# A change to a kernel

A Trainium2 kernel in raw Bass. Each change is traced through the code before it is run; then its result is given, and at the end why.

## The inputs

From the reference program:

~~~python
D_MODEL = 1024
BATCH = 1
SEQ = 256
DEPTH = 2
CTX_LEN = 256
GRID_W = 64
FOURIER_WIDTH = D_MODEL // 4
FOURIER_GROUPS = 4
FOURIER_GROUP_DIM = FOURIER_WIDTH // FOURIER_GROUPS
POOL_WINDOWS = (2, 4, 8, 16)
POOL_WIDTH = D_MODEL // 4
POOL_GROUP_DIM = POOL_WIDTH // len(POOL_WINDOWS)
HEAD_DIM = 64
Q_WIDTH = D_MODEL // 2
N_HEADS = Q_WIDTH // HEAD_DIM
N_KV_HEADS = N_HEADS // 4
GQA_GROUP = N_HEADS // N_KV_HEADS
KV_WIDTH = N_KV_HEADS * HEAD_DIM
ROPE_THETA = 10000.0
ROPE_AX_FREQS = HEAD_DIM // 4
Q_BLOCK = 128
N_BRANCHES = 3
OFF_P = FOURIER_WIDTH
OFF_Q = OFF_P + POOL_WIDTH
OFF_K = OFF_Q + Q_WIDTH
OFF_V = OFF_K + KV_WIDTH
OFF_G = OFF_V + KV_WIDTH
IN_COLS = OFF_G + N_BRANCHES * D_MODEL
PEER_HEADS = 8
PEER_KEYS = 128
PEER_EXPERTS = PEER_KEYS * PEER_KEYS
PEER_TOPK = 16
PEER_KEY_DIM = 128
PEER_QDIM = 2 * PEER_KEY_DIM
PEER_CHUNK = 128
EPS = 1e-6
MIX_WIDTH = 2 * D_MODEL
BLOCK = 128
SWA_HEADS = (MIX_WIDTH // 4) // HEAD_DIM
SWA_WINDOW = 128
def setup_inputs(seed=0):
    out = dict(first_inputs(seed))
    for name, value in second_inputs(seed + 1).items():
        if name != "x":
            out[name + "_2"] = value
    return out
def setup_inputs(seed=0):
    import zlib
    import numpy as np
    out = dict(_drawn_inputs(seed))
    spreads = {}
    factors = {'ctx': 2.732,
     'norm_mix': 4.743,
     'pool_scale': 6.209,
     'q_norm': 8.0,
     'k_norm': 8.0,
     'norm_ffn': 3.415,
     'swa_sinks_2': 8.0,
     'ssm_norm_w_2': 3.658,
     'norm_xq_w_2': 8.0,
     'norm_mem_w_2': 8.0}
    for name, (base, spread) in spreads.items():
        noise = np.random.default_rng([zlib.crc32(name.encode()), seed]).standard_normal(out[name].shape)
        drawn = base * np.exp(spread * noise) if base else spread * noise
        out[name] = jnp.asarray(drawn.astype(out[name].dtype))
    for name, factor in factors.items():
        out[name] = (out[name] * factor).astype(out[name].dtype)
    return out
~~~

## The kernel

This version passes the check below. Parts that the changes do not touch are left out, as marked.

~~~python
from contextlib import ExitStack
from itertools import islice
import numpy as np
import concourse.bass as bass
from concourse import mybir
from concourse.alu_op_type import AluOpType as ALU
ACT = mybir.ActivationFunctionType
F32 = mybir.dt.float32
U32 = mybir.dt.uint32
I32 = mybir.dt.int32
AX = mybir.AxisListType.X
P = 128
DM = 1024
# ... lines 14 to 21 left out
TOPK = 16
PEER_HEADS = 8
PICKS = PEER_HEADS * TOPK
CANDIDATES = 4 * 16 + 12 * 4
EXPERTS = 128 * 128
ROWS = 10
DIAGS = 8
# ... lines 29 to 31 left out
ADA_FIRST, ADA_BLOCKS = 4, 12
# ... lines 33 to 38 left out
        self.sem = nc.alloc_semaphore(name)
# ... lines 40 to 87 left out
def build_kernel(nc, io, out):
    ctx = ExitStack()
    def area(name, cols, dt=F32):
        return nc.alloc_sbuf_tensor(name, [P, cols], dt)[:, :]
    ring = area("ring", 2 * SLOT)
    stream = area("stream", 4 * DM).rearrange("p (t d) -> p t d", t=4)
# ... lines 94 to 114 left out
    psum = nc.alloc_psum_tensor("psum", [P, 8, 512], F32)
# ... lines 116 to 120 left out
    step_v, step_a = signal("step_v"), signal("step_a")
# ... lines 122 to 129 left out
    rows_used = signal("rows_used")
    pe_rows = signal("pe_rows")
    asked, answered = signal("asked"), signal("answered")
    diag_ready = signal("diag_ready")
# ... lines 134 to 141 left out
    def chain(eng, step, ins):
        ins.then_inc(*step.one())
        eng.wait_ge(*step.now())
# ... lines 145 to 152 left out
    def merge_jobs(part):
        jobs = [(cb, br) for cb in range(2) for br in range(3)]
        if part in ("first", "last"):
            return [(cb, br, True, True) for cb, br in jobs if (br == 2) == (part == "last")]
        if part == "kept":
            return [(cb, br, True, False) for cb, br in jobs if br == 2]
        if part == "late":
            return [(cb, br, False, True) for cb, br in jobs if br == 2]
        return [(cb, br, True, part == "all" or br < 2) for cb, br in jobs]
# ... lines 162 to 169 left out
    def plan_merge(l, part):
        for cb, br, gates, branches in merge_jobs(part):
# ... lines 172 to 190 left out
        for b in range(3):
            plan_block(("conv", l, b), w, W2_TOKEN_COLS + 512 * b, W2_TOKEN_COLS + 512 * b + 512)
        plan_block(("dt", l), w, W2_COLS - 16, W2_COLS)
        for b in W2_FIRST + W2_REST + W2_LAST:
            plan_block(("w_in2", l, b), w, 512 * b, min(512 * b + 512, W2_TOKEN_COLS))
        for half in range(2):
            for b in range(2):
                plan_block(("w_out2", l, b, half), io["w_out_2"][l][1024 * half:1024 * half + 1024, :],
                           512 * b, 512 * b + 512)
        plan_memory(l, ("w_mq_2", "w_mo_2"))
    def plan_memory(l, names):
        for name in names:
            for b in range(2):
                plan_block((name, l, b), io[name][l], 512 * b, 512 * b + 512)
    plan_ada()
    for _ in range(2):
        plan_w_in(0)
        if not guest_loads:
            plan_merge(0, "early")
            plan_merge(0, "late")
        else:
            n0 = len(plan)
            plan_merge(0, "first")
            branches_beside(n0, 0)
            plan_merge(0, "last")
        plan_out(0)
        if not guest_loads:
            first_guest = len(plan)
            guest_loads.add(first_guest)
    plan_w_in(1)
    n0 = len(plan)
    plan_merge(1, "first")
    branches_beside(n0, 1)
    plan_merge(1, "kept")
    guest_loads.update(range(first_guest, len(plan)))
    after_gathers = [(len(plan), 2)]
    plan_block(("w_in_kv", 1), io["w_in"][1], 1024, 1280)
    plan_merge(1, "late")
    plan_out(1)
    first_guest = len(plan)
    for l in range(DEPTH):
        plan_memory(l, ("w_mk_2", "w_mv_2"))
    guest_loads.update(range(first_guest, len(plan)))
    after_gathers.append((len(plan), 3))
    plan_second(0)
    plan_second(1)
    used = []
    landing = []
    slot_of = []
    last_user = []
    turn = 0
    in_slot = [None] * (RING + 2)
    for n_load, (_, _, load_parts) in enumerate(plan):
        if n_load in beside_ring:
            slot = beside_ring[n_load][0]
        else:
            turn = (turn + 1) % (2 if n_load in guest_loads else RING)
            slot = turn
        slot_of.append(slot)
        last_user.append(in_slot[slot])
        in_slot[slot] = n_load
        landed[slot].one(16 * len(load_parts))
        landing.append(landed[slot].now())
    memory_kv = nc.dram_tensor("memory_kv", (DEPTH, P, 2, 2048), F32).ap()
    gathers_done = [0]
    issued = [0]
    def gathers_ahead(n):
        return max([count for first, count in after_gathers if n >= first], default=0)
    def slot_view(n):
        key, cols, parts = plan[n]
        k = parts[0][2].shape[1]
        place = beside_ring[n][1] if n in beside_ring else lent if slot_of[n] == 2 else ring[:, slot_of[n] * SLOT:(slot_of[n] + 1) * SLOT]
        return place[:, 0:k * cols].rearrange("p (k n) -> p k n", k=k)
    def issue_loads(sp, small=iter(()), each=4):
        while issued[0] < len(plan):
            n = issued[0]
            before = last_user[n]
            if before is not None and before >= len(used):
                return
            if slot_of[n] == 2 and gathers_ahead(n):
                if gathers_done[0] < gathers_ahead(n):
                    return
                sp.wait_ge(rows_used.sem, gathers_ahead(n) * 4 * PICKS)
                sp.wait_ge(pe_rows.sem, gathers_ahead(n) * 2 * PICKS)
            if n in beside_ring and beside_ring[n][3]:
                if beside_ring[n][2] not in lifted_free:
                    return
                sp.wait_ge(*lifted_free[beside_ring[n][2]])
            if before is not None:
                sp.wait_ge(*used[before])
            for p0, np_, src in plan[n][2]:
                sp.dma_start(slot_view(n)[p0:p0 + np_, :, :], src).then_inc(landed[slot_of[n]].sem, 16)
            issued[0] += 1
            for _ in range(each):
                next(small, None)
    def take(pe, key):
        n = len(used)
        assert plan[n][0] == key, (plan[n][0], key)
        pe.wait_ge(*landing[n])
        return slot_view(n)
    def release(signal_=None):
        used.append((signal_ or products).now())
    gather_count = [0]
    host = [None]
    def banks():
        return 6 if host[0] else 8
    def hosted():
        return host[0] and host[0].block
    def run_vector(vector, dve):
        for us in vector(dve) or ():
            us, n = us if isinstance(us, tuple) else (us, None)
            if host[0]:
                host[0].advance(dve, us)
                if n is not None:
                    host[0].mark(n)
    def whole(body):
        def run(eng):
            for _ in body(eng) or ():
                pass
        return run
    def run_stage(tensor=None, vector=None, scalar=None, sync=None):
        if hosted():
            return run_guest(host[0], tensor, vector, scalar, sync)
        if host[0]:
            return run_with_sums(host[0], tensor, vector, scalar, sync)
        with nc.Block(no_gpsimd_drain=True) as block:
            if tensor:
                block.tensor(whole(tensor))
            if vector:
                @block.vector
                def _(dve):
                    run_vector(vector, dve)
            if scalar:
                block.scalar(whole(scalar))
            @block.sync
            def _(sp):
                if sync:
                    sync(sp)
                issue_loads(sp)
    def run_with_sums(work, tensor, vector, scalar, sync):
        work.marks = [(0, work.row)]
        with nc.Block(no_gpsimd_drain=True) as block:
            @block.vector
            def _(dve):
                while work.row < work.target:
                    work.vector_sums(dve)
                if vector:
                    products.watch = work.mark
                    run_vector(vector, dve)
                    products.watch = None
            @block.tensor
            def _(pe):
                work.tensor_sums(pe, max(work.marks[0][1], work.target))
                for n in (tensor(pe) or () if tensor else ()):
                    work.tensor_sums(pe, work.rows_before(n) - (12 if work.row_pe < 8 else 4))
            @block.scalar
            def _(act):
                work.scalar_sums(act, work.target)
                for n in (scalar(act) or () if scalar else ()):
                    work.scalar_sums(act, work.rows_before(n))
                work.scalar_sums(act, work.row)
            @block.gpsimd
            def _(pool):
                work.pool_sums(pool)
            @block.sync
            def _(sp):
                if sync:
# ... lines 358 to 393 left out
    def setup_stage():
# ... lines 395 to 401 left out
        heights = [sum(n for _, n in pack) for pack in packs]
# ... lines 403 to 462 left out
    def load_inputs(sp):
        for t in range(2):
            sp.dma_start(stream[:, t, :], io["x"][0, t * P:t * P + P, :]).then_inc(*loaded.one(16))
            sp.dma_start(stream[:, 2 + t, :], io["ctx"][0, t * P:t * P + P, :]).then_inc(*loaded.one(16))
# ... lines 467 to 501 left out
    def gate_row(which, s):
        return gate_rows[:, (2 * which + s) * DM:(2 * which + s + 1) * DM]
# ... lines 504 to 510 left out
    def make_gain(dve, l, which, ns):
        m, name = ((1, "norm_mix"), (4, "norm_ffn"))[which]
        g = columns[:, where[name][0] + 8 * l:where[name][0] + 8 * l + 8]
        chain(dve, step_v, dve.scalar_tensor_tensor(
            out=gains[which][:, :, 0:ns], in0=mods_v[:, 8 * m:8 * m + 8, 0:ns], scalar=1.0,
# ... lines 516 to 552 left out
    class ModulationSums:
# ... lines 554 to 565 left out
        def firsts(self, row):
            return 8 * sum(n == 2 for n in self.width[:row // 8]) + (row % 8 if row < self.count and self.width[row // 8] == 2 else 0)
# ... lines 568 to 598 left out
        def vector_sums(self, dve):
            i, k = divmod(self.row, 8)
            if self.width[i] == 2:
                if k % 4 == 0:
                    self.await_load(dve, self.row)
                acc, w = self.partial(i, 0), self.weights(self.row)
                if k == 0:
                    self.await_place(dve, i)
                    dve.tensor_scalar(acc, w, cond[:, k, 0:1], None, ALU.mult).then_inc(self.first_steps.sem, 1)
                else:
                    dve.wait_ge(self.first_steps.sem, self.firsts(self.row))
                    dve.scalar_tensor_tensor(out=acc, in0=w, scalar=cond[:, k, 0:1], in1=acc, op0=ALU.mult, op1=ALU.add)\
# ... lines 611 to 626 left out
        def pool_sums(self, pool):
            while self.row_pool <= self.row:
# ... lines 629 to 633 left out
                if k:
# ... lines 635 to 637 left out
                    acc = self.partial(i, self.width[i] - 1)
                    pool.tensor_tensor(out=acc, in0=self.weights(self.row_pool), in1=acc, op=ALU.add)\
# ... lines 640 to 663 left out
    def gates_of(gate_list, row0=0):
# ... lines 665 to 677 left out
        def scalar(act):
            for q in range(len(gate_list) // 4):
                act.wait_ge(*products.at(4 * q + 4))
                w, s, k = gate_list[4 * q]
                act.copy(gate_row(w, s)[:, P * k:P * k + 512], psum[:, q, :]).then_inc(*read_a.one())
# ... lines 683 to 685 left out
    def rest_of_modulation(sums):
        open_stage()
        tensor, gates, scalar = gates_of(gate_entries(0, range(2)))
        def vector(dve):
            dve.wait_ge(sums.summed.sem, ADA_BLOCKS - ADA_FIRST)
# ... lines 691 to 696 left out
    def keep_second_modulation(dve, sums):
        dve.wait_ge(sums.summed.sem, len(sums.blocks))
# ... lines 699 to 702 left out
    def add_rest_of_second(dve, sums, j0, j1, count):
        dve.wait_ge(sums.summed.sem, count)
        raw = psum[:, 7, 0:96].rearrange("p (j s) -> p j s", s=2)
        chain(dve, step_v, dve.tensor_tensor(out=mods_v[:, j0:j1, 0:1], in0=raw[:, j0:j1, 0:1],
                                             in1=ada_bias(1, j0, j1, 1), op=ALU.add))
    def rest_of_second(sums, j0, j1, count):
        open_stage()
        def vector(dve):
            add_rest_of_second(dve, sums, j0, j1, count)
# ... lines 712 to 725 left out
    def first_gain(which, k, s):
        return norm_cols[:, 16 * which + 2 * k + s:16 * which + 2 * k + s + 1]
    def first_shift(which, k, s):
        j = (0 if which == 0 else 3) * 8 + k
        return mods[:, 2 * j + s:2 * j + s + 1]
    def inverse_root(dve, dst, sums, scratch, count):
        w = dst.shape[1]
        v, y, t = (scratch[:, w * i:w * i + w] for i in range(3))
        chain(dve, step_v, dve.tensor_scalar(v, sums, 1.0 / count, NORM_EPS, ALU.mult, ALU.add))
# ... lines 735 to 741 left out
    def norm_stage(tiles, gain, shift, place=None, sync=None):
        open_stage()
        n, nb = len(tiles), banks()
        def scalar(act):
            for i, t in enumerate(tiles):
                act.activation(mixed_v[:, t, :], stream[:, t, :], ACT.Square,
# ... lines 748 to 756 left out
        def vector(dve):
            for i0 in range(0, n, 2):
# ... lines 759 to 762 left out
                for t in tiles[i0:i0 + 2]:
                    dve.tensor_scalar(mixed_v[:, t, :], stream[:, t, :], stats[:, 16 + t:17 + t], None,
# ... lines 765 to 826 left out
    def raw_turn_stage(gain, sync=None):
        open_stage()
        def tensor(pe):
            for g in range(4):
                for q in range(4):
                    k = 4 * (g % 2) + q
                    mm = pe.transpose(psum[:, g, q * P:q * P + P], stream[:, g // 2, k * P:k * P + P], ident)
# ... lines 834 to 842 left out
        def scalar(act):
            for t in range(2):
                act.activation(mixed_v[:, t, :], stream[:, t, :], ACT.Square,
# ... lines 846 to 869 left out
    def linear_stage(jobs, beside=None, sync=None, ahead=None):
# ... lines 871 to 888 left out
        def tensor(pe):
            g = 0
            for job in jobs:
# ... lines 892 to 901 left out
                k_total = sum(w.shape[1] for w in weights)
                k0 = 0
                for j, w in enumerate(weights):
                    pe.wait_ge(*landing[len(used)])
                    for q, it in enumerate(items):
# ... lines 907 to 914 left out
                        for kk in range(w.shape[1]):
                            k, cols = k0 + kk, w.shape[2]
                            if kind == "rows":
                                mm = pe.matmul(psum[:, b % nb, 0:cols], lhs(k, it), w[:, kk, :],
# ... lines 919 to 932 left out
        def vector(dve):
# ... lines 934 to 938 left out
            for g, (job, it, e) in enumerate(groups):
# ... lines 940 to 945 left out
                if isinstance(dst, tuple):
                    how, gate, c0 = dst
                    x = stream[:, it, c0:c0 + 512]
# ... lines 949 to 1108 left out
    def attention_stage(units, temps, wide, filler=()):
# ... lines 1110 to 1112 left out
        pieces = sum(len(tiles) for _, tiles, _, _ in filler) * KD
# ... lines 1114 to 1131 left out
        def empty(act):
            g = 0
            for key, tiles, _, store in filler:
                for t in tiles:
                    act.wait_ge(*filled.at(g + 1))
                    store(act, t, psum[:, 6 + g % 2, :]).then_inc(*emptied.one())
# ... lines 1138 to 1277 left out
    def merge_stage(l, s, part="all", place=None, beside=None):
# ... lines 1279 to 1281 left out
        jobs = merge_jobs(part)
# ... lines 1283 to 1331 left out
        def vector(dve):
            others = beside(dve) if beside else iter(())
            for q, ((cb, br, gates, branches), t) in enumerate(units):
# ... lines 1335 to 1350 left out
                acc = mixed_v[:, t, 512 * cb:512 * cb + 512]
                dst = acc if br == 0 else tmp
# ... lines 1353 to 1359 left out
                if br:
                    chain(dve, step_v, dve.tensor_tensor(out=acc, in0=acc, in1=tmp, op=ALU.add))
# ... lines 1362 to 1373 left out
    picks_u = area("picks_u", 4 * PICKS, U32).rearrange("p (t j) -> p t j", t=4)
    probs_g = area("probs_g", 4 * PICKS).rearrange("p (t j) -> p t j", t=4)
# ... lines 1376 to 1467 left out
    def sixteen(dve, searches):
        last = [None] * len(searches)
        for part in range(5):
            for i, (values, indices, src) in enumerate(searches):
                if last[i]:
                    dve.wait_ge(*last[i])
                span = slice(0, 8) if part < 3 else slice(8, 16)
                if part in (0, 3):
                    ins = dve.max(values[:, span], src)
                elif part in (1, 4):
# ... lines 1478 to 1484 left out
        both = search_area(t)[:, 0:2 * CANDIDATES].rearrange("p (i n) -> p i n", i=2)
# ... lines 1486 to 1515 left out
        chain(dve, step_v, dve.tensor_tensor(out=first, in0=first, in1=scratch_u, op=ALU.max))
        chain(dve, step_v, dve.tensor_scalar(rough, first, 4.0, None, ALU.mult))
        chain(dve, step_v, dve.scalar_tensor_tensor(out=rough, in0=first, scalar=12.0, in1=rough, op0=ALU.add, op1=ALU.min))
        chain(dve, step_v, dve.scalar_tensor_tensor(out=second, in0=rough, scalar=-4.0, in1=pos, op0=ALU.mult, op1=ALU.add))
    def pair_indices(dve, t, h):
        cols = slice(TOPK * h, TOPK * h + 2 * TOPK)
# ... lines 1522 to 1528 left out
        places(dve, pos_u[:, cols], pair_u[0], pair_f[0], pair_f[1])
# ... lines 1530 to 1537 left out
            dve.wait_ge(*last[i])
            eq4 = hot[i].rearrange("p (h j r) -> p h j r", h=2, r=16)
            keys = best_i[:, 2 * h:2 * h + 4, :].rearrange("p (h s) k -> p h s k", s=2)[:, :, i, :]
            step(i, dve.tensor_tensor(out=eq4, in0=eq4, in1=keys.unsqueeze(2).broadcast_to([P, 2, TOPK, 16]), op=ALU.mult))
        for i in range(2):
            dve.wait_ge(*last[i])
            step(i, dve.tensor_reduce(gathered_i[i][:, cols], hot[i].rearrange("p (j r) -> p j r", r=16), AX, ALU.add))
    def write_picks(dve, l, t):
        chain(dve, step_v, dve.scalar_tensor_tensor(out=side_f, in0=gathered_i[0], scalar=128.0, in1=gathered_i[1],
                                                    op0=ALU.mult, op1=ALU.add))
        if l:
            chain(dve, step_v, dve.tensor_scalar(side_f, side_f, float(l * EXPERTS), None, ALU.add))
        dve.tensor_copy(picks_u[:, t, :], side_f).then_inc(*picked.one())
    def last_picks(l, t, after):
        open_stage()
        def vector(dve):
            pair_indices(dve, t, PEER_HEADS - 2)
            dve.wait_ge(*step_v.now())
            write_picks(dve, l, t)
            after(dve)
        run_stage(vector=vector)
    def probabilities(t):
        open_stage()
        vector, scalar = softmax_work(t)
        run_stage(vector=vector, scalar=scalar)
    def softmax_work(t):
        def vector(dve):
            tv = top.rearrange("p (h k) -> p h k", k=TOPK)
            chain(dve, step_v, dve.tensor_reduce(spare[:, 0:8], tv, AX, ALU.max))
            dve.tensor_tensor(out=tv, in0=tv, in1=spare[:, 0:8].unsqueeze(2).broadcast_to([P, 8, TOPK]),
                              op=ALU.subtract).then_inc(*ready_v.one())
            yield 3.6
            dve.wait_ge(*ready_a.at(1))
            gv = probs_g[:, t, :].rearrange("p (h k) -> p h k", k=TOPK)
            chain(dve, step_v, dve.tensor_reduce(spare[:, 8:16], gv, AX, ALU.add))
            chain(dve, step_v, dve.reciprocal(spare[:, 16:24], spare[:, 8:16]))
            chain(dve, step_v, dve.tensor_tensor(out=gv, in0=gv, in1=spare[:, 16:24].unsqueeze(2).broadcast_to([P, 8, TOPK]),
                                                 op=ALU.mult))
        def scalar(act):
            yield None
            act.wait_ge(*ready_v.at(1))
            act.activation(probs_g[:, t, :], top, ACT.Exp).then_inc(*ready_a.one())
        return vector, scalar
    def topk_stage(l, t):
        open_stage()
        hot = search_area(t)
        softmax, scalar = softmax_work(t)
        def step(dve, ins):
            chain(dve, step_v, ins)
        def vector(dve):
            if t % 2:
                if stored.total:
                    dve.wait_ge(*stored.now())
                for i, _ in enumerate(search_work(dve, t)):
                    yield 2.6 if i % 3 == 2 else 2.2
                dve.wait_ge(*step_v.now())
            step(dve, dve.tensor_copy(best_i, best_u))
            yield 1.5
            places(dve, pos_u, side_u, side_f, second_f)
            for side in range(2):
                yield 3.6
                eq = hot.rearrange("p (j r) -> p j r", r=16)
                step(dve, dve.tensor_tensor(out=eq, in0=(side_f, second_f)[side].unsqueeze(2).broadcast_to([P, PICKS, 16]),
                                            in1=iota16.unsqueeze(1).broadcast_to([P, PICKS, 16]), op=ALU.is_equal))
                eq4 = hot.rearrange("p (h j r) -> p h j r", h=PEER_HEADS, r=16)
                keys = best_i.rearrange("p (h s) k -> p h s k", s=2)[:, :, side, :]
                step(dve, dve.tensor_tensor(out=eq4, in0=eq4, in1=keys.unsqueeze(2).broadcast_to([P, PEER_HEADS, TOPK, 16]),
                                            op=ALU.mult))
                yield 3.6
                step(dve, dve.tensor_reduce(gathered_i[side], eq, AX, ALU.add))
            write_picks(dve, l, t)
            yield from softmax(dve)
        run_stage(vector=vector, scalar=scalar)
    dots = area("dots", PICKS)
    EARLY, LATE = PICKS - 16, 16
    BEHIND = 3
    WEIGH = 8
    kept_row = psum[:, 6:8, :].rearrange("p a b -> p (a b)")
    tables_dram = [io[n].rearrange("l n d -> (l n) d") for n in ("peer_u", "peer_v")]
    diags = [heads[:, P * i:P * i + P] for i in range(DIAGS)]
# ... lines 1618 to 1623 stand in the diff
        def __init__(self, block, s, scratch):
            self.block, self.s = block, s
            self.first = rows_used.total
            self.count = 4 * PICKS
            self.row = self.row_pe = self.row_act = 0
            self.owed = 0.0
            self.scratch = scratch
            self.row_us = None
            self.limit = self.count
            self.marks = []
        def place(self, row):
            ph, j = divmod(row, PICKS)
            return 2 * self.s + ph // 2, ph % 2, j, self.first + row
        def mark(self, n):
            self.marks.append((n, self.row))
        def rows_before(self, n):
            if n is None:
                return self.row
            return min([max(row for m, row in self.marks if m <= n)] + [row for m, row in self.marks if m >= n])
        def advance(self, dve, us):
            self.owed += us
            while self.row < self.limit and self.owed >= self.row_us[self.row // PICKS % 2]:
                self.owed -= self.row_us[self.row // PICKS % 2]
                self.vector_row(dve)
        def reach(self, row):
            @self.block.vector
            def _(dve):
                while self.row < row:
                    self.vector_row(dve)
            @self.block.tensor
            def _(pe):
                self.tensor_rows(pe, row)
            @self.block.scalar
            def _(act):
                self.scalar_rows(act, row)
        def host(self, stage, row_us, limit=4 * PICKS):
            self.row_us, self.limit, self.owed = row_us, limit, 0.0
            stage()
        def keep(self, dve, t):
            dve.tensor_copy(kept_row, mixed_v[:, t, :]).then_inc(*kept.one())
            dve.wait_ge(*kept.now())
        def vector_row(self, dve):
            t, which, j, r = self.place(self.row)
            if which == 0 and j == 0 and self.row:
                self.keep(dve, t)
            if which == 0 and j == EARLY:
                dve.wait_ge(rows_used.sem, r)
                self.ask(dve, t, 0, EARLY)
            if which == 0 and j == EARLY + WEIGH:
                self.weigh(dve, t, 0, EARLY, 2 * (r // (2 * PICKS)) + 1)
            if which == 1 and j == 0:
                dve.wait_ge(rows_used.sem, r)
            if which == 1 and j == LATE - WEIGH:
                self.ask(dve, t, EARLY, PICKS)
            if which == 1 and j == LATE:
                self.weigh(dve, t, EARLY, PICKS, 2 * (r // (2 * PICKS)) + 2)
            dve.wait_ge(gathered[r % ROWS].sem, 16 * (r // ROWS + 1))
            src, weight = row_slot(r), dots[:, j:j + 1]
            if which == 0:
# ... lines 1683 to 1689 stand in the diff
                    dve.wait_ge(rows_used.sem, r)
                    dve.scalar_tensor_tensor(out=acc, in0=part, scalar=weight, in1=acc, op0=ALU.mult, op1=ALU.add)\
                       .then_inc(rows_used.sem, 1)
                if j == PICKS - 1:
                    dve.wait_ge(rows_used.sem, r + 1)
                    dve.wait_ge(pe_rows.sem, v_index(r + 1))
                    self.store(dve, t)
            self.row += 1
        def scalar_rows(self, act, stop):
            while self.row_act < stop:
                t, which, j, r = self.place(self.row_act)
                self.row_act += 1
                if which == 0 and j == EARLY:
                    self.answer(act, 0, EARLY, 2 * (r // (2 * PICKS)) + 1)
                if which == 1 and j == LATE - WEIGH:
                    self.answer(act, EARLY, PICKS, 2 * (r // (2 * PICKS)) + 2)
                if which == 0:
                    continue
                n = v_index(r)
                if j == 0:
                    act.wait_ge(rows_used.sem, r)
                if j == EARLY:
                    act.wait_ge(rows_used.sem, r - EARLY + LATE + 1)
                if n >= DIAGS:
                    act.wait_ge(pe_rows.sem, n - DIAGS + 1)
                act.activation(diags[n % DIAGS], ident, ACT.Copy, scale=dots[:, j:j + 1]).then_inc(diag_ready.sem, 1)
        def tensor_rows(self, pe, stop, behind=0):
            stop = max(stop - behind, stop // (2 * PICKS) * 2 * PICKS)
            while self.row_pe < stop:
                t, which, j, r = self.place(self.row_pe)
                self.row_pe += 1
                if which == 0:
                    continue
                n = v_index(r)
                if j == 0:
# ... lines 1725 to 1731 stand in the diff
            dots_ = dots[:, c0:c1]
            c = -2.0 * float(np.sqrt(2.0 / np.pi))
            chain(dve, step_v, dve.tensor_tensor(out=cube, in0=dots_, in1=dots_, op=ALU.mult))
            chain(dve, step_v, dve.tensor_scalar(cube, cube, 0.044715 * c, c, ALU.mult, ALU.add))
            chain(dve, step_v, dve.tensor_tensor(out=arg, in0=cube, in1=dots_, op=ALU.mult))
            dve.tensor_scalar(arg, arg, 80.0, -80.0, ALU.min, ALU.max).then_inc(*asked.one())
        def answer(self, act, c0, c1, nth):
            arg, power = (v[:, c0:c1] for v in self.scratch[1:3])
            act.wait_ge(asked.sem, nth)
            act.activation(power, arg, ACT.Exp).then_inc(*answered.one())
        def weigh(self, dve, t, c0, c1, nth):
            power, low, part = (v[:, c0:c1] for v in self.scratch[2:5])
            dots_, probs = dots[:, c0:c1], probs_g[:, t, c0:c1]
            chain(dve, step_v, dve.tensor_tensor(out=part, in0=dots_, in1=probs, op=ALU.mult))
            dve.wait_ge(answered.sem, nth)
            chain(dve, step_v, dve.tensor_scalar(low, power, 1.0, None, ALU.add))
            chain(dve, step_v, dve.reciprocal(low, low))
            chain(dve, step_v, dve.tensor_tensor(out=dots_, in0=low, in1=part, op=ALU.mult))
        def store(self, dve, t):
            chain(dve, step_v, dve.tensor_tensor(out=kept_row, in0=kept_row, in1=gate_row(1, t // 2), op=ALU.mult))
            chain(dve, step_v, dve.tensor_tensor(out=stream[:, t, :], in0=kept_row, in1=stream[:, t, :], op=ALU.add))
    begun = [0]
    def experts_stage(s, gelu_row, guests, sync=None, follows=None):
        first, picked0 = rows_used.total, 2 * gather_count[0]
        gather_count[0] += 1
        def gather(pool, row, tile0, first, picked0):
            r, back = first + row, first + row - ROWS
            t, which, j = tile0 + row // (2 * PICKS), row // PICKS % 2, row % PICKS
            if which == 0 and j == 0:
                pool.wait_ge(picked.sem, picked0 + t % 2 + 1)
            if back >= 0:
                pool.wait_ge(rows_used.sem, back + 1)
                if back // PICKS % 2:
                    pool.wait_ge(pe_rows.sem, v_index(back) + 1)
            if row < ROWS and r % ROWS == ROWS - 1:
                pool.wait_ge(kept.sem, picked0 + 1)
            pool.indirect_dma_start(
                out=row_slot(r), out_offset=None, in_=tables_dram[which],
                in_offset=bass.IndirectOffsetOnAxis(ap=picks_u[:, t, j:j + 1], axis=0),
            ).then_inc(gathered[r % ROWS].sem, 16)
        def gpsimd(pool):
            for row in range(begun[0], 4 * PICKS):
                gather(pool, row, 2 * s, first, picked0)
            if follows is not None:
                for row in range(until_kept):
                    gather(pool, row, 2 * follows, first + 4 * PICKS, picked0 + 2)
        until_kept = (ROWS - 1 - first - 4 * PICKS) % ROWS if follows is not None else 0
        with nc.Block(no_gpsimd_drain=follows is not None) as block:
            work = RowWork(block, s, [gelu_row[:, PICKS * i:PICKS * i + PICKS] for i in range(6)])
            block.gpsimd(gpsimd)
            if sync:
                block.sync(sync)
            @block.vector
            def _(dve):
                work.keep(dve, 2 * s)
            host[0] = work
            for guest in guests:
                if isinstance(guest, int):
                    work.reach(guest)
                else:
                    work.host(*guest)
            host[0] = None
            work.reach(work.count)
            @block.sync
            def _(sp):
                issue_loads(sp)
                if stored.total:
                    sp.wait_ge(*stored.now())
        rows_used.total += PICKS * 4
        gathers_done[0] += 1
        begun[0] = until_kept
    def turn_heads(s, tiles):
        q_t, k_t = heads[:, 2048:3072].rearrange("p (c t) -> p c t", c=4), heads[:, 3072:3584]
        groups = []
        for t in tiles:
            j = t - 2 * s
            src = rotated(t) if j < 2 else mixed_v[:, t, 0:640]
            if j < 2:
                groups.append(([src[:, c * P:c * P + P] for c in range(4)],
                               [(0, 512, q_t[:, :, j * P:j * P + P], HD ** -0.5)]))
            groups.append(([src[:, 512:640]], [(0, 128, k_t[:, j * P:j * P + P], 1.0)]))
        turn_stage(groups)
    def first_attention(s):
        q_t, k_t = heads[:, 2048:3072].rearrange("p (c t) -> p c t", c=4), heads[:, 3072:3584]
        tiles = (2 * s, 2 * s + 1)
        key_tiles = [0, 1, 2, 3] if s == 0 else [2, 3]
        def values(k, half):
            if k < 2:
                return proj1[:, k, 1152 + 64 * half:1216 + 64 * half]
            return context_kv[:, k - 2, 128 + 64 * half:192 + 64 * half]
        units = []
        for t in tiles:
            for half in range(2):
                for c in range(4):
                    rows = slice(64 * half, 64 * half + 64)
                    span = slice((t % 2) * P, (t % 2) * P + P)
                    units.append(dict(
                        keys=P * len(key_tiles), scores=[(q_t[rows, c, span], k_t[rows, 0:P * len(key_tiles)])],
                        outputs=[dict(values=lambda k, half=half: values(k, half), p0=64 * half, np=64, c0=0, w=128,
                                      turned=True, dst=attn_t[s][rows, c, span])]))
        wide = P * len(key_tiles)
        attention_stage(units, sims_area[:, 0:7 * wide], wide)
    cos1 = tables[:, 3328:3456].rearrange("p (t d) -> p t d", t=2)
    sin1 = tables[:, 3456:3584].rearrange("p (t d) -> p t d", t=2)
    def attention_base(s):
        def base(t):
            if s == 0 and t >= 2:
                return context_kv[:, t - 2, 0:128]
            return proj1[:, t % 2, 512:1152]
        return base
    def input_norm(l, tiles, place=None, sync=None):
        norm_stage(tiles, lambda k, t: first_gain(0, k, t // 2), lambda k, t: first_shift(0, k, t // 2), place, sync)
    def project(l, s, with_context, place, sync=None):
        tiles = [2 * s, 2 * s + 1]
        def lhs(k, t):
            return normed(k, t) if place is None else turned_s[place][:, k, (t % 2) * P:(t % 2) * P + P]
        def store(t, b):
            if s == 0 and t >= 2:
                return context_kv[:, t - 2, :]
            return proj1[:, t % 2, 512 * b:min(512 * b + 512, 1280)]
        linear_stage([([("w_in", l, b)], "rows", tiles + [2, 3] if b == 2 and with_context else tiles, lhs,
                       lambda t, b=b: store(t, b)) for b in range(3)], sync=sync)
# ... lines 1854 to 1873 left out
    def to_keys(l, s):
        tiles = [2 * s, 2 * s + 1]
        return [lambda: turn_mixed(s, HALVED),
                lambda: linear_stage([([("w_out", l, b)], "rows", tiles, normed, ("add", lambda t: gate_row(0, s), 512 * b))
# ... lines 1878 to 1880 left out
    def first_block():
        places = ([(1024 * (i % 4), i - 4) for i in range(8)] + [(2048 + 1024 * (i % 2), i - 2) for i in range(8, 12)]
                  + [(2048 + 512 * i, 10) for i in range(2)])
        sums = ModulationSums("head_sums", [(0, b) for b in range(ADA_FIRST, ADA_BLOCKS)] + [(1, b) for b in range(6)], places)
        ada_stage(load_beside)
        project_, branch, merge, turn, attend, merge_late = mix_latents(0, await_small)
        host[0] = sums
        sums.host(lambda: input_norm(0, [0, 1, 2, 3], None, more_of_small))
        sums.host(project_, 3.0)
        sums.host(branch)
        sums.host(merge, 2.75)
        sums.host(turn)
        sums.host(attend, 6.5)
        sums.host(merge_late, 2.4)
        sums.host(lambda: rest_of_modulation(sums), None, ROWS_OF_FIRST)
        turn, out_, norm, back, keys = to_keys(0, 0)
        sums.host(turn)
        sums.host(out_, 2.5)
        sums.host(norm)
        sums.host(back)
        sums.host(keys, 2.0)
        sums.host(lambda: last_picks(0, 0, after=lambda dve: keep_second_modulation(dve, sums)), None, sums.count)
        host[0] = None
        def beside(stages, row_us, limit=4 * PICKS):
            return [(stage, row_us, limit) for stage in stages]
        wide, slim = (1.2, 0.45), (0.4, 0.4)
        search = lambda l, t: beside([lambda: topk_stage(l, t)], slim, 2 * PICKS)
        experts_stage(0, gate_row(0, 0), beside([lambda: probabilities(0), lambda: expert_gates(range(2))] + mix_context_first(0), wide) + [PICKS] + search(0, 1)
# ... lines 1909 to 1911 left out
        experts_stage(1, gate_row(0, 1), beside([second_modulation] + early[:4], wide) + [PICKS] + search(0, 3)
                      + beside(early[4:], wide))
        sums = ModulationSums("middle_sums", [(1, b) for b in range(6, ADA_BLOCKS)],
                              [(c0, i - 4) for i, c0 in enumerate((1024, 1536, 3072, 3584, 1024, 1536))])
        host[0] = sums
        for stage, pace in zip(mix_late(1), (None, 2.6, None, None, 4.8, 2.0)):
            sums.host(stage, pace)
        turn, out_, norm, back, keys = to_keys(1, 0)
        sums.host(turn)
        sums.host(out_, 1.8)
        sums.host(lambda: rest_of_second(sums, 24, 40, 4), None, 32)
        sums.host(norm)
        sums.host(back)
        sums.host(keys, 3.4)
        sums.host(lambda: last_picks(1, 0, after=lambda dve: add_rest_of_second(dve, sums, 40, 48, 6)), None, sums.count)
        host[0] = None
        memory = [lambda l=l: memory_stages(l) for l in range(DEPTH)]
        experts_stage(0, gate_row(0, 1), beside([lambda: probabilities(0), await_memory, lambda: expert_gates(range(1)), memory[0]], wide) + [PICKS] + search(1, 1)
# ... lines 1930 to 1951 left out
    def load_second(sp):
        sp.dma_start(tables[:, 0:2304], io["second"]).then_inc(*loaded.one(16))
        for t in range(2):
            sp.dma_start(stream[:, 2 + t, :], io["mem_2"][0, t * P:t * P + P, :]).then_inc(*loaded.one(16))
# ... lines 1956 to 1960 left out
    def memory_stages(l):
# ... lines 1962 to 1965 left out
        linear_stage(
            [([("w_mk_2", l, b)], "cols", [0, 1, 2, 3], lambda k, _: turned_s[1][:, k, :],
# ... lines 1968 to 1974 left out
    def small_work(l):
        z = soft[:, 176:224].rearrange("p (t h) -> p t h", t=2)
        e, r, s, acc = (soft[:, 224 + 48 * i:272 + 48 * i].rearrange("p (t h) -> p t h", t=2) for i in range(4))
# ... lines 1978 to 1983 left out
        def vector(dve, banks, products_before):
# ... lines 1985 to 1998 left out
            step(dve.tensor_scalar(acc, s, 1.0 / 19, None, ALU.mult))
            for odd in (17, 15, 13, 11, 9, 7, 5, 3):
                step(dve.scalar_tensor_tensor(out=acc, in0=acc, scalar=1.0 / odd, in1=s, op0=ALU.add, op1=ALU.mult))
            step(dve.scalar_tensor_tensor(out=acc, in0=acc, scalar=1.0, in1=r, op0=ALU.add, op1=ALU.mult))
            step(dve.tensor_scalar(acc, acc, 2.0, None, ALU.mult))
            step(dve.scalar_tensor_tensor(out=softened, in0=z, scalar=0.0, in1=acc, op0=ALU.max, op1=ALU.add))
# ... lines 2005 to 2059 left out
    def second_attention(l):
# ... lines 2061 to 2094 left out
        def store(b):
            def to_gates(act, t, src):
                cols = min(512, W2_TOKEN_COLS - 512 * b)
                return act.activation(proj2[:, t, 512 * b:512 * b + cols], src[:, 0:cols], ACT.Copy, scale=roots[:, t:t + 1])
            return to_gates
        attention_stage(units, turned[:, 2048:3840], 256, [(("w_in2", l, b), range(2), normed, store(b)) for b in W2_LAST])
    x_rows = turned[:, 0:2048].rearrange("p (t d) -> p t d", t=2)
    x_dt = turned[:, 2048:4096].rearrange("p (t d) -> p t d", t=2)
    def ssm_stage(l, y_t):
# ... lines 2104 to 2182 left out
        def add_half(dve, b):
            for t in range(2):
                dve.wait_ge(*filled.at(5 + 2 * b + t))
                x = stream[:, t, 512 * b:512 * b + 512]
# ... lines 2187 to 2311 left out
    def final_stage():
# ... lines 2313 to 2321 left out
        def scalar(act):
            for t in range(2):
                act.activation(mixed_v[:, t, :], stream[:, t, :], ACT.Square,
                               accum_out=stats[:, t:t + 1]).then_inc(*ready_a.one())
        def vector(dve):
# ... lines 2327 to 2329 left out
            for t in range(2):
                dve.scalar_tensor_tensor(out=mixed_v[:, t, :], in0=stream[:, t, :], scalar=stats[:, 16 + t:17 + t],
# ... lines 2332 to 2361 left out
~~~

## The check

Each version is built for the chip and then run in the instruction-level simulator with its race detector on. The run must end, and the outputs must be finite and agree with the reference within bounds. A version can fail by a data race, a semaphore race, a deadlock, NaN or inf, wrong values, a read of memory that it has not written, or a refusal by the build. The simulator fills memory that was never written with NaN and refuses most reads of bytes that still belong to an earlier tile.

## Change 1, to the kernel above

~~~diff
--- before.py
+++ after.py
@@ -1618,6 +1618,8 @@
     def row_slot(r):
         u = r % ROWS
         return row_slots[u] if u < 9 else mixed_v[:, 2 * (r // (4 * PICKS) % 2), :]
+    def tensor_cols(r):
+        return 320 if r // (2 * PICKS) in (3, 5) else 512
     def v_index(r):
         return r // (2 * PICKS) * PICKS + max(0, r % (2 * PICKS) - PICKS)
     class RowWork:
@@ -1683,7 +1685,7 @@
                 dve.scalar_tensor_tensor(out=src, in0=src, scalar=1.0, in1=kept_row, op0=ALU.mult, op1=ALU.mult,
                                          accum_out=weight).then_inc(rows_used.sem, 1)
             else:
-                acc, part = kept_row[:, 512:1024], src[:, 512:1024]
+                acc, part = (v[:, tensor_cols(r):1024] for v in (kept_row, src))
                 if j == 0:
                     dve.tensor_scalar(acc, part, weight, None, ALU.mult).then_inc(rows_used.sem, 1)
                 else:
@@ -1725,7 +1727,8 @@
                     pe.wait_ge(rows_used.sem, r)
                 pe.wait_ge(gathered[r % ROWS].sem, 16 * (r // ROWS + 1))
                 pe.wait_ge(diag_ready.sem, n + 1)
-                pe.matmul(kept_row[:, 0:512], diags[n % DIAGS], row_slot(r)[:, 0:512],
+                cols = tensor_cols(r)
+                pe.matmul(kept_row[:, 0:cols], diags[n % DIAGS], row_slot(r)[:, 0:cols],
                           start=j == 0, stop=j == PICKS - 1).then_inc(pe_rows.sem, 1)
         def ask(self, dve, t, c0, c1):
             cube, arg = (v[:, c0:c1] for v in self.scratch[0:2])
~~~

### Trace

1. The diff, hunk by hunk.
- Hunk 1 adds `tensor_cols(r)`: 320 when `r // (2 * PICKS)` is 3 or 5, else 512. It touches no memory.
- Hunk 2 makes the VectorE share of a value row `kept_row[:, tensor_cols(r):1024]` and `src[:, tensor_cols(r):1024]`. It touches PSUM banks 6 and 7, the row slots and `rows_used`.
- Hunk 3 makes the matmul write `kept_row[:, 0:cols]` from `row_slot(r)[:, 0:cols]`. It touches bank 6, `pe_rows`, `diag_ready` and `gathered`.

2. Which rows take 320? `PICKS` is 8 × 16 = 128, so a tile spans 256 rows and a stage 512. `place` returns `r = self.first + row` with `self.first = rows_used.total`, and each stage ends with `rows_used.total += PICKS * 4`. Stage firsts are 0, 512 and 1024 for the three printed calls. Index 3 is r = 768..1023, the second tile of `experts_stage(1, gate_row(0, 1), ...)`. Index 5 is r = 1280..1535, the second tile of the third call. The branches use `tensor_cols` only for `which == 1`, so the changed rows are 896..1023 and 1408..1535. Rows below 896 behave as before.

3. Where do the columns lie? `psum` is `[P, 8, 512]` in F32, one 2 KiB bank per middle index. `kept_row = psum[:, 6:8, :]` flattened puts columns 0..511 in bank 6 and 512..1023 in bank 7. Before the change TensorE wrote bank 6 only and VectorE worked in bank 7 only. At 320, TensorE writes bank 6 columns 0..319 (bytes 0..1279). VectorE reads and writes columns 320..1023: 192 columns of bank 6 (bytes 1280..2047) and all of bank 7. Both cover all 128 partitions, so all four quadrants of bank 6 are shared.

4. Are the values covered? 320 + 704 = 1024 columns, each with one owner. At j = 0 the matmul has `start=j == 0` and VectorE overwrites its part with `dve.tensor_scalar(acc, part, weight, None, ALU.mult)`. The Trainium skill, "PSUM — Partial Sum Buffer", says the first matmul of a group clears written-bits over the bank, not data, and that VectorE writes leave the bits alone. No matmul addresses columns 320..511 in these rows, so VectorE's sum there survives the clear. `keep` had written all 1024 columns earlier, so nothing unwritten is read. The arithmetic is unchanged.

5. Are the operands legal? The matmul output of 320 fp32 columns fits one bank. The VectorE output is fp32, contiguous within the partition and starts at byte 1280, a multiple of 4. `scalar_tensor_tensor` has one PSUM tensor input, `in1=acc`, with `in0=part` in SBUF. The span crosses from bank 6 into bank 7; the Trainium skill, "Advanced Engine Details and Errata", states that trn2 allows one instruction to read several PSUM banks. No space is added.

6. Does anything order the two engines on bank 6 at r = 896 (j = 0)? VectorE runs `dve.wait_ge(rows_used.sem, r)`, value 896, then the wait on `gathered[6]` at 16 × 90 = 1440, then writes columns 320..1023. TensorE runs `pe.wait_ge(rows_used.sem, r)`, also 896, the same `gathered[6]` wait, and `pe.wait_ge(diag_ready.sem, n + 1)` with n = `v_index(896)` = 3 × 128 + 0 = 384. ScalarE raises `diag_ready` to 385 after `rows_used` ≥ 896 and `pe_rows` ≥ 377. The value 896 is reached by VectorE's row 895, the last `which == 0` row; VectorE's row 896 raises it to 897, and TensorE does not wait for that. VectorE has no `pe_rows` wait at this row. Both instructions are released by the same events and neither waits on the other.

7. A middle row, r = 950 (j = 54, n = 438). VectorE waits `rows_used` ≥ 950 and `gathered[0]` ≥ 1536. TensorE waits `gathered[0]` ≥ 1536 and `diag_ready` ≥ 439. The gather of row 950 waited for row 940 on both engines: `rows_used` ≥ 941 and `pe_rows` ≥ `v_index(940) + 1` = 429. That holds the engines within ten rows of each other, and inside that window their bank 6 accesses overlap freely. At j = `EARLY` = 112 ScalarE waits `rows_used` ≥ r − 112 + 17 = 913, which orders only rows up to 912 before later matmuls.

8. The last row, r = 1023. `dve.wait_ge(pe_rows.sem, v_index(r + 1))` with value 512 comes after VectorE's own accumulate and guards only `store`. The row slots stay protected by the gather's two waits, and all semaphore counts are as before, so no deadlock or semaphore race arises.

9. Weighing. The bytes of the two engines are disjoint, but the Trainium skill, "PSUM — Partial Sum Buffer", says a TensorE write and a VectorE access to one bank and quadrant collide even at different columns, and must be guarded by bank. Raw Bass adds no such wait. The missing order holds on every schedule from r = 896, ahead of any value fault, and recurs at r = 1408. The forecast is a PSUM bank conflict on bank 6, reported as a data race.

Verdict before the run: it fails with a data race (chance of passing: 6 in 100).

### Result

The version failed with a data race.

~~~text
PsumBankConflict: PSUM bank conflict (core 0): PE WRITE(psum) and the earlier DVE WRITE(psum) both use PSUM bank 6, partitions 0-31, and nothing orders them: the earlier instruction is DVE instruction #2202 and engine PE is only synchronized with DVE instructions through #2201.
Prior Instruction I-15960 : DVE TensorScalarPtr wait:S[gathered6]>=1440 out=[dt.float32@psum_set+3392:[[4096, 128], [1, 704]]] in=[dt.float32@turned_set+320:[[4096, 128], [1, 704]], dt.float32@dots_set:[[128, 128], [1, 1]]] op0=AluOpType.mult reverse0=False op1=AluOpType.bypass reverse1=False apply_transpose=False is_tensor_scalar_addr=False is_scalar_tensor_tensor=False is_tensor_tensor_scan=False negate_second_output=False  update:S[rows_used]++1
Current Instruction I-16369 :  PE Matmult wait:S[diag_ready]>=385 out=[dt.float32@psum_set+3072:[[4096, 128], [1, 320]]] in=[dt.float32@turned_set:[[4096, 128], [1, 320]], dt.float32@heads_set:[[4096, 128], [1, 128]]] start_tensor_calc=True stop_tensor_calc=False tile_size=(128, 128) tile_position=(0, 0)  update:S[pe_rows]++1
~~~

## Trying a fix

Steps 3, 6 and 9 found it: at r = 896 DVE's 704-column write at `psum_set+3392` and PE's 320-column matmul at `+3072` share bank 6 unordered, `gathered6` >= 1440 and `diag_ready` >= 385 notwithstanding. Accumulating columns 320..511 in SBUF avoids per-row waits, which could deadlock with the interleaved guests.

~~~diff
--- before.py
+++ after.py
@@ -1686,5 +1686,7 @@
                                          accum_out=weight).then_inc(rows_used.sem, 1)
             else:
-                acc, part = (v[:, tensor_cols(r):1024] for v in (kept_row, src))
+                acc, part = kept_row[:, 512:1024], src[:, 512:1024]
+                if tensor_cols(r) < 512:
+                    self.side_sum(dve, j, src[:, tensor_cols(r):512], weight)
                 if j == 0:
                     dve.tensor_scalar(acc, part, weight, None, ALU.mult).then_inc(rows_used.sem, 1)
@@ -1696,4 +1698,7 @@
                     dve.wait_ge(rows_used.sem, r + 1)
                     dve.wait_ge(pe_rows.sem, v_index(r + 1))
+                    if tensor_cols(r) < 512:
+                        summed = kept_row[:, tensor_cols(r):512].rearrange("p (a b) -> p a b", a=2)
+                        chain(dve, step_v, dve.tensor_copy(summed, self.side))
                     self.store(dve, t)
             self.row += 1
@@ -1751,4 +1756,11 @@
             chain(dve, step_v, dve.reciprocal(low, low))
             chain(dve, step_v, dve.tensor_tensor(out=dots_, in0=low, in1=part, op=ALU.mult))
+        def side_sum(self, dve, j, src, weight):
+            part = src.rearrange("p (a b) -> p a b", a=2)
+            if j == 0:
+                ins = dve.tensor_scalar(self.side, part, weight, None, ALU.mult)
+            else:
+                ins = dve.scalar_tensor_tensor(out=self.side, in0=part, scalar=weight, in1=self.side, op0=ALU.mult, op1=ALU.add)
+            chain(dve, step_v, ins)
         def store(self, dve, t):
             chain(dve, step_v, dve.tensor_tensor(out=kept_row, in0=kept_row, in1=gate_row(1, t // 2), op=ALU.mult))
@@ -1782,4 +1794,5 @@
         with nc.Block(no_gpsimd_drain=follows is not None) as block:
             work = RowWork(block, s, [gelu_row[:, PICKS * i:PICKS * i + PICKS] for i in range(6)])
+            work.side = gelu_row[:, 3 * PICKS:5 * PICKS].rearrange("p (a b) -> p a b", a=2)[:, :, 0:96]
             block.gpsimd(gpsimd)
             if sync:
~~~

During value rows VectorE stays in bank 7; it enters bank 6 only after the `pe_rows` wait before `store`. The 192 side columns use columns 0..95 of `low` and `part`, idle after the early `weigh`; the late one uses 112..127. `chain` finishes each side sum before `rows_used` rises, so slot reuse stays ordered, and no new cross-engine wait can deadlock. Remaining risks are the two-block views, extra `step_v` counts, and unseen guest code; a pass is likely. Chance of passing: 84 in 100.

The patched version passed the check.

The run confirms that the patched version has no bank conflict at 896 or 1408; it was not run on a chip. It cures the fault: the 320-column matmul stays, and VectorE still sums the other 704 columns. "avoids per-row waits" holds only across engines: `chain` adds a `step_v` wait to each changed row. It gives up the single VectorE accumulate instruction in each changed row. The deadlock with guests is a guess at left-out lines.

## Why change 1 failed

The rule is in the message and in the Trainium skill, "PSUM — Partial Sum Buffer": two engines on one bank and quadrant need ordering even at disjoint columns. The two agree. In the passing kernel the split at 512 kept the accumulate in bank 7.

A chip could be harmed too (not run): where the two accesses coincide in time, the page reports `PSUM_COLLISION`, status 1004, with the VectorE write mostly dropped, this pairing measured on one host.

The trace in hindsight. Steps 3 and 6 decided it: they had the shared bank and the missing wait at row 896.

Step 3's "VectorE worked in bank 7 only" is false beyond the value accumulate: `keep`, the `which == 0` rows and `store` use bank 6 as well, ordered by `pe.wait_ge(rows_used.sem, r)` at j = 0 and the `pe_rows` wait at j = 127.

Step 6's "released by the same events" is false to the letter: the matmul also waits for `diag_ready` >= 385, as the step itself lists, but that count does not depend on VectorE's row 896. Step 2 counted only the printed `experts_stage` calls; the message confirms row 896. Step 5 backed a two-bank write with a statement about reads; the build accepted the 704-column output. Step 4's values with both shares in PSUM, and the recurrence at 1408, were not run: the patched version keeps the matmul there but sums columns 320..511 in SBUF. No second fault showed.

To carry over. When a change moves what TensorE, VectorE or ScalarE reads or writes in PSUM, map each access to its bank of 512 fp32 columns and its quadrants of 32 partitions. If two of these engines touch one bank and quadrant, find the waits that order the two instructions; disjoint columns do not suffice.
